# A change to a kernel

A Trainium2 kernel in raw Bass. Each change is traced through the code before it is run; then its result is given, and at the end why.

## The inputs

From the reference program:

~~~python
D_MODEL = 1024
BATCH = 1
SEQ = 512
DEPTH = 2
GRID_W = 64
CTX_LEN = 256
HEAD_DIM = 64
ROPE_THETA = 10000.0
Q_BLOCK = 128
RMS_EPS = 1e-6
H_A = 8
NOPE_A = 64
ROPE_A = 32
V_A = 64
Q_LORA = 384
KV_LORA = 256
H_B = 8
KV_B = 2
G_B = H_B // KV_B
AB_IN = Q_LORA + KV_LORA + ROPE_A + H_B * HEAD_DIM + 2 * KV_B * HEAD_DIM
AB_OUT = H_A * V_A + H_B * HEAD_DIM
H_C = 16
WIN_R = 8
WIN_C = 16
C_WIDTH = H_C * HEAD_DIM
N_GROUPS = 4
EXPERTS_PER_GROUP = 8
N_EXPERTS = N_GROUPS * EXPERTS_PER_GROUP
TOP_K = 2
D_EXPERT = 512
MOE_BLOCK = 128
N_EVEN = (DEPTH + 1) // 2
N_ODD = DEPTH // 2
RET_HEADS = 4
RET_HEAD_DIM = 128
RET_CHUNK = 128
DSA_HEADS = 8
DSA_HEAD_DIM = 64
DSA_PATTERNS = ((128, 1), (512, 4), (2048, 16))
DSA_BLOCK = 128
T5_BUCKETS = 32
T5_MAX_DIST = 2048
MLSTM_HEADS = 4
MLSTM_HEAD_DIM = 256
MLSTM_CHUNK = 128
MLSTM_CONV = 4
D_FF = 2816
FFN_CONV = 3
LN_EPS = 1e-5
DEEPNORM_ALPHA = (2.0 * DEPTH) ** 0.25
DEEPNORM_BETA = (8.0 * DEPTH) ** -0.25
N_ODD_2 = DEPTH // 2
def setup_inputs(seed=0):
    out = dict(first_inputs(seed))
    for name, value in second_inputs(seed + 1).items():
        if name != "x":
            out[name + "_2"] = value
    return out
def setup_inputs(seed=0):
    import zlib
    import numpy as np
    out = dict(_drawn_inputs(seed))
    spreads = {}
    factors = {'norm_mix': 2.919,
     'mla_q_norm': 5.634,
     'mla_kv_norm': 3.095,
     'gqa_q_norm': 6.619,
     'gqa_k_norm': 6.248,
     'na_rpb': 8.0,
     'moe_b_rg': 8.0,
     'moe_b_re': 4.073,
     'rel_bias_2': 6.45,
     'odd_conv_w_2': 5.348,
     'ffn_conv_b_2': 8.0}
    for name, (base, spread) in spreads.items():
        noise = np.random.default_rng([zlib.crc32(name.encode()), seed]).standard_normal(out[name].shape)
        drawn = base * np.exp(spread * noise) if base else spread * noise
        out[name] = __import__('jax').numpy.asarray(drawn.astype(out[name].dtype))
    for name, factor in factors.items():
        out[name] = (out[name] * factor).astype(out[name].dtype)
    return out
~~~

## The kernel

This version passes the check below. Parts that the changes do not touch are left out, as marked.

~~~python
import math
from contextlib import ExitStack
import numpy as np
import concourse.bass as bass
from concourse import mybir
F32 = mybir.dt.float32
F32R = mybir.dt.float32r
I32 = mybir.dt.int32
ACT = mybir.ActivationFunctionType
ALU = mybir.AluOpType
AX = mybir.AxisListType
PART = 128
BANK = 512
D = 1024
DC = D // PART
CTX, SEQ = 256, 512
TOK = CTX + SEQ
CTX_T, SEQ_T, TOK_T = CTX // PART, SEQ // PART, TOK // PART
LAT = slice(CTX, TOK)
DEPTH = 2
# ... lines 21 to 26 left out
H_C, WIN_R, WIN_C = 16, 8, 16
REL_R, REL_C = 2 * WIN_R - 1, 2 * WIN_C - 1
BAND_ROWS = PART
N_GROUPS, PER_GROUP, N_EXPERTS, D_EXPERT = 4, 8, 32, 512
EC = D_EXPERT // PART
SLOTS = 128
# ... lines 33 to 38 left out
FC = D_FF // PART
# ... lines 40 to 64 left out
    return np.repeat(ang.T, 2, axis=0).astype(np.float32)
# ... lines 66 to 121 left out
    def __init__(self, n, src, dst, gain, bias, sums, size, gated=None):
        self.gated = gated
        self.n, self.src, self.dst, self.gain, self.bias, self.sums, self.inv_n = n, src, dst, gain, bias, sums, 1.0 / size
class Load:
    def __init__(self, slot, source, ring, after):
        self.slot, self.source, self.ring, self.after = slot, source, ring, after
class Ready:
    def __init__(self, ahead):
        self.ahead, self.ring, self.after = ahead, None, None
class Product:
    def __init__(self, operands, shape, take, load, engine, finish):
        self.operands, self.shape, self.take, self.load, self.engine, self.finish = operands, shape, take, load, engine, finish
# ... lines 134 to 147 left out
        self.eng, self.sem, self.n = eng, sem, 0
# ... lines 149 to 163 left out
    def sem(name):
        sems.append(nc.alloc_semaphore(f"{tag}_{name}"))
        return sems[-1]
    return sb, ps, sem
def load_stage(nc, A, K, P):
    with ExitStack() as ctx:
        sb, ps, sem = scope(nc, ctx, "load")
# ... lines 171 to 173 left out
        const_in, tokens_in, rows_in = sem("const_in"), sem("tokens_in"), sem("rows_in")
# ... lines 175 to 258 left out
def conditioning_stage(nc, A, P):
    SLABS = 6 * D // BANK
    SLOTS_IN = 4
    TURNS = SLABS // SLOTS_IN
    with ExitStack() as ctx:
        sb, ps, sem = scope(nc, ctx, "ada")
        slab = [sb(f"slab{s}", [PART, DC, BANK]) for s in range(SLOTS_IN)]
        rows = sb("rows", [2, DEPTH, 6 * D])
        acc = [ps(f"acc{s}", [2, BANK]) for s in range(SLOTS_IN)]
# ... lines 268 to 321 left out
def norm_stage(nc, P, tag, jobs, eps, center=False, ahead=None):
    C = max(len(j.src) for j in jobs)
    with ExitStack() as ctx:
        sb, ps, sem = scope(nc, ctx, tag)
# ... lines 326 to 392 left out
def modulate_jobs(P, l, which, spans):
    return [NormJob(
        n=t.stop - t.start,
        src=[P.x[:, c, t] for c in range(DC)],
# ... lines 397 to 407 left out
    def __init__(self, slab, operands, shape, take, engine=None, finish=None):
        self.slab, self.operands, self.shape, self.take, self.engine, self.finish = slab, operands, shape, take, engine, finish
def split_stage(nc, P, tag, x, slabs, products, first, engines=("act", "dve"), banks=8):
    n_x = x.shape[-1]
    with ExitStack() as ctx:
        sb, ps, sem = scope(nc, ctx, tag)
# ... lines 414 to 431 left out
        def result(n):
# ... lines 433 to 499 left out
def product_stage(nc, P, tag, loads, products, engines=("act", "dve"), banks=8, ahead=None):
    with ExitStack() as ctx:
        sb, ps, sem = scope(nc, ctx, tag)
# ... lines 503 to 524 left out
        def result(n):
# ... lines 526 to 557 left out
        if "dve" in engines:
            @block.vector
            def _(dve):
                link = Link(dve, step)
                for n, p in enumerate(products):
                    if engine_of[n] == "dve":
                        dve.wait_ge(ready, n + 1)
                        p.take("dve", result(n), link).then_inc(taken["dve"], 1)
# ... lines 566 to 589 left out
def wide(t):
# ... lines 591 to 593 left out
def rope_stage(nc, P, tag, K, items, spread=None, also=None):
    with ExitStack() as ctx:
        sb, ps, sem = scope(nc, ctx, tag)
# ... lines 597 to 631 left out
        if spread:
            @block.scalar
            def _(act):
                act.wait_ge(rotated, len(items))
                for src, dst in spread:
                    nc.scalar.activation(dst, src, ACT.Copy).then_inc(copied, 1)
# ... lines 638 to 640 left out
        self.before = 0
# ... lines 642 to 650 left out
def attention_stage(nc, P, tag, runs, groups, n_keys, ahead=None):
# ... lines 652 to 662 left out
    with ExitStack() as ctx:
        sb, ps, sem = scope(nc, ctx, tag)
# ... lines 665 to 710 left out
        def _(pe):
            pe.sem_inc(turned_ready, 2)
# ... lines 713 to 725 left out
            def body(run, i, after, j):
# ... lines 727 to 750 left out
                for u in range(U):
# ... lines 752 to 755 left out
                    if waiting is not None:
# ... lines 757 to 767 left out
        def _(act):
            act.sem_inc(turned_taken, 1)
            act.sem_inc(mixed_taken, 2)
            if not biased:
                act.sem_inc(scores_free, 2)
            def exponent(run, i, u):
# ... lines 774 to 779 left out
                src = raised[u % 2] if biased else scores[u % 2]
# ... lines 781 to 783 left out
                if not biased:
                    act.wait_ge(exp_ready, n_tile + 1)
                    act.sem_inc(scores_free, 1)
            def body(run, i, after, j):
                n_turn = i + run.before
                def copy_turned(u):
# ... lines 790 to 793 left out
                    nc.scalar.activation(probs_t[s][g][:, 0:keys // PART, t * PART:(t + 1) * PART],
                                         turned[:, 0:keys].rearrange("p (c q) -> p c q", q=PART), ACT.Copy).then_inc(turned_taken, 1)
                def take(m):
# ... lines 797 to 799 left out
                    nc.scalar.activation(run.out(i, s, groups[g].tiles[0][0], n), mixed[m % 2][s * HEAD:(s + 1) * HEAD, 0:n],
                                         ACT.Copy).then_inc(mixed_taken, 1)
# ... lines 802 to 818 left out
        def _(dve):
            if biased:
                dve.sem_inc(scores_free, 2)
            dve.sem_inc(probs_ready, 2)
            def find_top(run, i, u):
# ... lines 824 to 828 left out
                src = scores[u % 2]
                if biased:
                    dve.wait_ge(probs_ready, n_turn * U + u + 1)
                    src = raised[u % 2]
# ... lines 833 to 843 left out
                    dve.sem_inc(scores_free, 1)
                nc.vector.tensor_reduce(top[:, u % 2:u % 2 + 1], src[:, 0:keys], AX.X, ALU.max, negate=True).then_inc(top_ready, 1)
# ... lines 846 to 861 left out
            for run in runs:
                for s in range(2):
                    if run.halves:
                        nc.vector.memset(run.q[s][run.own(1 - s), :], 0.0).then_inc(cleared, 1)
                    else:
                        dve.sem_inc(cleared, 1)
# ... lines 868 to 961 left out
        P.o = P.h
# ... lines 963 to 989 left out
    split_stage(nc, P, tag, o, slabs, products, first, engines=("dve",))
def extra_blocks(n_tok):
    return (2 * n_tok - 2) // SLOTS
BLOCKS_MAX = N_EXPERTS + extra_blocks(TOK)
def expert_stage(nc, A, K, P, l, first_tok):
    n_tok = TOK - first_tok
    NT = n_tok // PART
    EXTRA = extra_blocks(n_tok)
    BLOCKS = N_EXPERTS + EXTRA
    LOGITS = N_GROUPS + N_EXPERTS
    tag = f"moe{l}"
    with ExitStack() as ctx:
        sb, _, sem = scope(nc, ctx, tag)
        w_gate = [sb(f"w_gate{s}", [PART, DC, D_EXPERT]) for s in range(2)]
        w_up = [sb(f"w_up{s}", [PART, DC, D_EXPERT]) for s in range(2)]
        w_down = [sb(f"w_down{s}", [PART, EC, D]) for s in range(2)]
        slot_token = sb("slot_token", [SLOTS, BLOCKS], I32)
        row_of = sb("row_of", [PART, NT, 2], I32)
        weight = sb("weight", [PART, NT, 2])
        extra_expert = sb("extra_expert", [PART, EXTRA], I32)
        n_extra = sb("n_extra", [PART, 1], I32)
        wide_in = [sem(f"wide_in{s}") for s in range(2)]
        down_in = [sem(f"down_in{s}") for s in range(2)]
        def expert_weights(sp, s, e):
            sp.dma_start(w_gate[s][:], A["moe_w_gate"][l, e].rearrange("a (p c) n -> p (a c) n", c=DC)).then_inc(wide_in[s], 16)
            sp.dma_start(w_up[s][:], A["moe_w_up"][l, e].rearrange("a (p c) n -> p (a c) n", c=DC)).then_inc(wide_in[s], 16)
        def route():
            with ExitStack() as ctx:
# ... lines 1018 to 1029 left out
                before = sb("before", [PART, NT + 1, N_EXPERTS])
# ... lines 1031 to 1056 left out
                def _(sp):
# ... lines 1058 to 1060 left out
                    sp.dma_start(b_route[:, N_GROUPS:], A["moe_b_re"][l:l + 1, :].to_broadcast([PART, N_EXPERTS])).then_inc(consts_in, 16)
                    for name, t in (("earlier", earlier), ("count", count), ("token", token)):
                        sp.dma_start(t[:], K[name]).then_inc(consts_in, 16)
                    for t in range(NT):
                        sp.wait_ge(rows_act, t + 1)
                        sp.wait_ge(rows_dve, t + 1)
                        sp.dma_start(P.h_dram[t * PART:(t + 1) * PART, :], h_rows[:, t % ROWS]).then_inc(rows_out[t % ROWS], 16)
                    for s in range(2):
                        expert_weights(sp, s, bass.ds(s, 1))
                        sp.dma_start(w_down[s][:], rows_of(A["moe_w_down"][l, s])).then_inc(down_in[s], 16)
# ... lines 1071 to 1109 left out
                def _(act):
                    for t in range(NT):
# ... lines 1112 to 1114 left out
                        nc.scalar.activation(h_rows[:, t % ROWS, 0:BANK], turned[t % 2][:, 0:BANK], ACT.Copy).then_inc(rows_act, 1)
# ... lines 1116 to 1120 left out
                def _(dve):
                    for t in range(NT):
# ... lines 1123 to 1125 left out
                        nc.vector.tensor_copy(h_rows[:, t % ROWS, BANK:D], turned[t % 2][:, BANK:D]).then_inc(rows_dve, 1)
# ... lines 1127 to 1148 left out
                    first_largest(open_e[:], N_EXPERTS, 0, chosen[:, 0])
                    link(V.scalar_tensor_tensor(open_e[:], chosen[:, 0], 4 * MASKED, open_e[:], ALU.mult, ALU.add))
                    first_largest(open_e[:], N_EXPERTS, 1, chosen[:, 1])
# ... lines 1152 to 1166 left out
                    link(V.tensor_scalar(extra_of[:], counts, float(SLOTS), None, ALU.is_gt))
                    for j in range(2, (n_tok - 1) // SLOTS + 1):
                        link(V.scalar_tensor_tensor(extra_of[:], counts, float(SLOTS * j), extra_of[:], ALU.is_gt, ALU.add))
                    link(V.tensor_tensor_scan(blocks_after[:], P.ones[:, 0:N_EXPERTS], extra_of[:], 0.0, ALU.mult, ALU.add))
                    link(V.tensor_tensor(blocks_before[:], blocks_after[:], extra_of[:], ALU.subtract))
                    link(V.tensor_copy(n_extra[:], blocks_after[:, N_EXPERTS - 1:N_EXPERTS]))
                    link(V.tensor_tensor(ended[:], count[:, 0:EXTRA].unsqueeze(2).to_broadcast([PART, EXTRA, N_EXPERTS]),
                                         blocks_after[:].unsqueeze(1).to_broadcast([PART, EXTRA, N_EXPERTS]), ALU.is_ge))
                    link(V.tensor_reduce(extra_f[:], ended[:], AX.X, ALU.add))
                    link(V.tensor_scalar(extra_expert[:], extra_f[:], float(N_EXPERTS - 1), None, ALU.min))
                    for j in range(2):
                        link(V.tensor_tensor(work[:], chosen[:, j], ranks[:], ALU.mult))
                        link(V.tensor_reduce(rank[:, j, :], work[:], AX.X, ALU.add))
                        link(V.tensor_scalar(turn[:, j, :], rank[:, j, :], float(SLOTS), None, ALU.is_ge))
                        for m in range(2, (n_tok - 1) // SLOTS + 1):
                            link(V.scalar_tensor_tensor(turn[:, j, :], rank[:, j, :], float(SLOTS * m), turn[:, j, :], ALU.is_ge, ALU.add))
                        link(V.scalar_tensor_tensor(place[:, j, :], turn[:, j, :], -float(SLOTS), rank[:, j, :], ALU.mult, ALU.add))
                        link(V.tensor_tensor(work[:], chosen[:, j], blocks_before[:].unsqueeze(1).to_broadcast([PART, NT, N_EXPERTS]), ALU.mult))
                        link(V.tensor_reduce(block_of[:, j, :], work[:], AX.X, ALU.add))
                        link(V.scalar_tensor_tensor(block_of[:, j, :], block_of[:, j, :], float(N_EXPERTS - 1), turn[:, j, :], ALU.add, ALU.add))
                        link(V.tensor_tensor(block_of[:, j, :], block_of[:, j, :], index[:, j, :], ALU.subtract))
                        link(V.tensor_scalar(more[:, j, :], turn[:, j, :], 0.0, None, ALU.is_gt))
                        link(V.tensor_tensor(more[:, j, :], more[:, j, :], block_of[:, j, :], ALU.mult))
                        link(V.tensor_tensor(block_of[:, j, :], more[:, j, :], index[:, j, :], ALU.add))
                        link(V.scalar_tensor_tensor(row_of[:, :, j], block_of[:, j, :], float(SLOTS), place[:, j, :], ALU.mult, ALU.add))
                        dve.sem_inc(placed, 1)
                        for t in range(NT):
                            V.tensor_scalar(slot_hot[:, j, t, :], count[:, 0:SLOTS], place[:, j, t:t + 1], None, ALU.is_equal).then_inc(hot_ready, 1)
                    dve.wait_ge(slots_ready, 1)
                    V.tensor_copy(slot_token[:], slot_ps).then_inc(slots_taken, 1)
                    dve.wait_ge(slots_taken, 1)
        def blocks_run():
            with ExitStack() as ctx:
                sb, ps, sem = scope(nc, ctx, tag + "b")
                rows_in = [sb(f"rows_in{s}", [SLOTS, D]) for s in range(2)]
                token_now = [sb(f"token_now{s}", [SLOTS, 1], I32) for s in range(2)]
                feats = [sb(f"feats{s}", [PART, DC, SLOTS]) for s in range(2)]
                silu = [sb(f"silu{s}", [PART, EC, SLOTS]) for s in range(2)]
                hidden = [sb(f"hidden{s}", [PART, EC, SLOTS]) for s in range(2)]
                result = [sb(f"result{s}", [SLOTS, D]) for s in range(2)]
                HALF = DC // 2
                turned_lo, turned_hi = (ps(n, [PART, HALF, PART])[:, :, 0:SLOTS] for n in ("turned_lo", "turned_hi"))
                gate_ps = [ps(f"gate_ps{s}", [PART, EC, PART])[:, :, 0:SLOTS] for s in range(2)]
                up_ps = [ps(f"up_ps{s}", [PART, EC, PART])[:, :, 0:SLOTS] for s in range(2)]
                result_ps = ps("result_ps", [SLOTS, D])
                index_ready, index_seen = sem("index_ready"), sem("index_seen")
# ... lines 1213 to 1219 stand in the diff
                    by_chunk = rows_in[s][:].rearrange("t (p c) -> t c p", c=DC)
# ... lines 1221 to 1232 stand in the diff
                        for f in range(EC):
# ... lines 1234 to 1239 stand in the diff
                    def _(sp):
                        with sp.Fori(1, PAIRS) as i:
                            for s in range(2):
                                sp.wait_ge(wide_done, i * 2 + s - 1)
                                expert_weights(sp, s, bass.ds(i * 2 + s, 1))
# ... lines 1245 to 1250 stand in the diff
                            nc.gpsimd.tensor_copy(token_now[s][:], slot_token[:, s:s + 1]).then_inc(index_ready, 1)
                            pool.wait_ge(index_ready, s + 1)
                            nc.gpsimd.indirect_dma_start(rows_in[s][:], None, P.h_dram[0:n_tok, :],
                                                         bass.IndirectOffsetOnAxis(ap=token_now[s][:], axis=0)).then_inc(gathered[s], 16)
                        with pool.Fori(0, PAIRS) as i:
                            for s in range(2):
                                pool.wait_ge(turned_ready, i * 2 + s + 1)
                                nc.gpsimd.tensor_copy(token_now[s][:], slot_token[:, bass.ds(i * 2 + s + 2, 1)]).then_inc(index_ready, 1)
                                pool.wait_ge(index_ready, i * 2 + s + 3)
                                pool.sem_inc(index_seen, 1)
                                nc.gpsimd.indirect_dma_start(rows_in[s][:], None, P.h_dram[0:n_tok, :],
                                                             bass.IndirectOffsetOnAxis(ap=token_now[s][:], axis=0)).then_inc(gathered[s], 16)
                        for s in range(2):
                            pool.wait_ge(gathered[s], PAIRS * 16 + 16)
                    @block.tensor
                    def _(pe):
                        pe.wait_ge(gathered[0], 16)
                        turn_rows(0).then_inc(turned_ready, 1)
                        with pe.Fori(0, PAIRS) as i:
                            for s in range(2):
                                e = i * 2 + s
# ... lines 1272 to 1278 stand in the diff
                                pe.wait_ge(hidden_ready, e + 1)
                                pe.wait_ge(result_act, e + 1)
                                pe.wait_ge(result_dve, e + 1)
                                down_products(s).then_inc(result_ready, 1)
                    @block.scalar
                    def _(act):
                        act.sem_inc(result_act, 1)
                        for s in range(2):
                            act.sem_inc(stored[s], 16)
                        act.wait_ge(turned_ready, 1)
                        nc.scalar.activation(feats[0][:, 0:HALF, :], turned_lo, ACT.Copy).then_inc(feats_act, 1)
# ... lines 1290 to 1296 stand in the diff
                                act.wait_ge(result_ready, e + 1)
                                act.wait_ge(stored[s], i * 16 + 16)
                                nc.scalar.activation(result[s][:, 0:BANK], result_ps[:, 0:BANK], ACT.Copy).then_inc(result_act, 1)
                                act.wait_ge(result_act, e + 2)
                                act.wait_ge(result_dve, e + 2)
                                act.dma_start(P.y_dram[bass.ds(e * SLOTS, SLOTS), :], result[s][:]).then_inc(stored[s], 16)
                        for s in range(2):
                            act.wait_ge(stored[s], PAIRS * 16 + 16)
                    @block.vector
                    def _(dve):
                        dve.sem_inc(result_dve, 1)
                        dve.wait_ge(turned_ready, 1)
                        nc.vector.tensor_copy(feats[0][:, HALF:DC, :], turned_hi).then_inc(feats_dve, 1)
                        with dve.Fori(0, PAIRS) as i:
# ... lines 1311 to 1316 stand in the diff
                                dve.wait_ge(result_ready, e + 1)
                                dve.wait_ge(stored[s], i * 16 + 16)
# ... lines 1319 to 1390 stand in the diff
                picked = [[sb(f"picked{n}{j}", [PART, D]) for j in range(2)] for n in range(2)]
                mixed = [sb(f"mixed{n}", [PART, D]) for n in range(2)]
                row_now = sb("row_now", [PART, NT, 2, 1], I32)
                turned = [ps(f"turned{n}", [PART, DC, PART]) for n in range(2)]
                picked_in = [P.pool_sems[l][3 + n] for n in range(2)]
                halved, mixed_ready, turned_ready, added = sem("halved"), sem("mixed_ready"), sem("turned_ready"), sem("added")
                block = ctx.enter_context(nc.Block())
                @block.gpsimd
                def _(pool):
                    for t in range(NT):
                        if t >= 2:
                            pool.wait_ge(mixed_ready, t - 1)
                        for j in range(2):
                            nc.gpsimd.indirect_dma_start(picked[t % 2][j][:], None, P.y_dram[0:BLOCKS * SLOTS, :],
                                                         bass.IndirectOffsetOnAxis(ap=row_of[:, t, j:j + 1], axis=0)).then_inc(picked_in[t % 2], 16)
                @block.tensor
                def _(pe):
                    for t in range(NT):
                        pe.wait_ge(mixed_ready, t + 1)
                        if t >= 2:
                            pe.wait_ge(added, (t - 1) * DC)
                        for c in range(DC):
                            last = nc.tensor.transpose(turned[t % 2][:, c, :], mixed[t % 2][:, c * PART:(c + 1) * PART], P.ident[:])
                        last.then_inc(turned_ready, 1)
                @block.vector
                def _(dve):
                    def mix(t):
                        dve.wait_ge(picked_in[t % 2], 32 * (t // 2 + 1))
                        if t >= 2:
                            dve.wait_ge(turned_ready, t - 1)
# ... lines 1421 to 1436 left out
        probe(nc, f"route{l}", [slot_token[:], row_of[:], weight[:], extra_expert[:], n_extra[:]])
        blocks_run()
        combine()
def clear_rows(P, sp):
    cols = P.zero.shape[-1]
    zero = P.zero[0:SLOTS].unsqueeze(1).to_broadcast([SLOTS, D // cols, cols])
    for b in range(N_EXPERTS, BLOCKS_MAX):
        sp.dma_start(P.y_dram[b * SLOTS:(b + 1) * SLOTS, :].rearrange("p (a b) -> p a b", b=cols), zero).then_inc(P.rows_cleared, 16)
CLEARED = 16 * (BLOCKS_MAX - N_EXPERTS)
# ... lines 1446 to 1450 left out
        sb, ps, sem = scope(nc, ctx, tag)
# ... lines 1452 to 1479 left out
def neighbourhood_mixer(nc, A, K, P, q, first, ahead):
    with ExitStack() as ctx:
# ... lines 1482 to 1485 left out
        for n in range(3 * D // HALF_SLAB):
            part, at = divmod(n, D // HALF_SLAB)
# ... lines 1488 to 1492 left out
            elif part == 1:
                feature_slab(nc, products, n, lambda j, at=at: k[:, 2 * at + j, :], wide(TOK))
# ... lines 1495 to 1526 left out
        HALF = H_C // 2
        for part in range(2):
            with ExitStack() as low:
                sb, _, _ = scope(nc, low, f"win{part}")
                table = sb("table", [PART, GRID_W, HALF, REL_R - 1])
                window_tables(nc, A, K, P, f"tab{part}", rpb_cols, slice(part * HALF, (part + 1) * HALF), table)
                pair0 = part * HALF // 2
                def source(i, s):
                    return (q[s * HEAD:(s + 1) * HEAD, bass.ds(i + pair0, 1), :],
                            v[:, :, bass.ds((i + pair0) * 2 * HEAD + s * HEAD, HEAD)])
                def keys(i, s):
                    return k[:, bass.ds(i + pair0, 1), :]
                def out(i, s, q0, n):
                    return q[s * HEAD:(s + 1) * HEAD, bass.ds(i + pair0, 1), q0:q0 + n]
                def bias(i, s, t):
                    j0 = REL_R // 2 - 1 - 2 * t
                    rows = table[:, :, bass.ds(i * 2 + s, 1), j0:j0 + ROWS].rearrange("p c a r -> p (a r) c")
                    return [(0, CTX, None), (CTX, SEQ, rows)]
                attention_stage(nc, P, f"attn_n{part}", [HeadPairs(PART, True, HALF // 2, source, keys, out, bias)], groups, TOK,
# ... lines 1546 to 1557 left out
def retention_stage(nc, K, P, q, k, v, y):
    with ExitStack() as ctx:
        sb, ps, sem = scope(nc, ctx, "ret")
# ... lines 1561 to 1563 left out
        acc = [ps(f"acc{n}", [PART, BANK]) for n in range(2)]
# ... lines 1565 to 1601 left out
        def _(act):
            for h in range(RET_H):
                act.wait_ge(acc_ready, (h + 1) * SEQ_T)
                nc.scalar.activation(y[:, h, :], acc[h % 2][:], ACT.Copy).then_inc(taken, 1)
def distance_tables(nc, A, K, P, table):
    SPAN = SEQ + PART
    with ExitStack() as ctx:
        sb, ps, sem = scope(nc, ctx, "dist")
# ... lines 1610 to 1612 left out
        acc = [ps(f"acc{n}", [PART, 2, BANK]) for n in range(2)]
# ... lines 1614 to 1642 left out
        def _(dve):
# ... lines 1644 to 1646 left out
            for h in range(DSA_H):
# ... lines 1648 to 1650 left out
                nc.vector.tensor_copy(rows[h % 2][:], acc[h % 2][:].rearrange("p b n -> p (b n)")[:, 0:SPAN]).then_inc(rows_ready, 1)
# ... lines 1652 to 1707 left out
        sb, ps, sem = scope(nc, ctx, "gates")
# ... lines 1709 to 1767 left out
def memory_stage(nc, K, P, q, k, v, gate_o, key_log, minus_top, floor, ahead):
    DCH = ML_D // PART
    with ExitStack() as ctx:
        sb, ps, sem = scope(nc, ctx, "mem")
# ... lines 1772 to 1778 left out
        acc = [[ps(f"acc{n}{e}", [PART, BANK]) for e in range(DCH + 1)] for n in range(2)]
        future_in, masked_ready, decay_ready, scores_ready = sem("future_in"), sem("masked_ready"), sem("decay_ready"), sem("scores_ready")
        weighted_ready, acc_ready, step, done = sem("weighted_ready"), sem("acc_ready"), sem("step"), sem("done")
# ... lines 1782 to 1788 left out
        def _(pe):
# ... lines 1790 to 1798 left out
            for n in range(N):
# ... lines 1800 to 1803 left out
                if h >= 2 and b == 0:
                    pe.wait_ge(done, (h - 1) * DCH)
# ... lines 1806 to 1822 left out
        def _(dve):
# ... lines 1824 to 1832 left out
            for n in range(N):
# ... lines 1834 to 1842 left out
                if b == SEQ_T - 1:
# ... lines 1844 to 1847 left out
                    for e in range(DCH):
                        link(V.tensor_tensor(part[e][:], acc[h % 2][e][:], size[:], ALU.mult))
                        V.tensor_tensor(P.o[:, h * DCH + e, LAT], part[e][:], gate_o[:, h * DCH + e, :], ALU.mult).then_inc(done, 1)
# ... lines 1851 to 1887 left out
def ffn_stage(nc, A, P, l, first):
# ... lines 1889 to 1891 left out
    with ExitStack() as ctx:
        sb, _, sem = scope(nc, ctx, tag)
        hidden = sb("hidden", [PART, FC, SEQ])
# ... lines 1895 to 1898 left out
        w_down = A["ffn_w_down_2"][l]
        with ExitStack() as up:
# ... lines 1901 to 1905 left out
            gate_ps = [ps(f"gate_ps{s}", [PART, BANK]) for s in range(2)]
            up_ps = [ps(f"up_ps{s}", [PART, BANK]) for s in range(2)]
            slab_in = [sem(f"slab_in{s}") for s in range(2)]
            acc_ready, conv_step, silu_ready, hidden_ready = sem("acc_ready"), sem("conv_step"), sem("silu_ready"), sem("hidden_ready")
# ... lines 1910 to 1913 left out
            def _(sp):
                first.wait(sp)
                for s in range(2):
                    sp.sem_inc(slab_in[s], 32)
# ... lines 1918 to 1922 left out
                for n, at in enumerate((0, (FC - 1) * PART)):
                    sp.dma_start(ends[:, n, :], w_down[at:at + PART, :]).then_inc(ends_in, 16)
                for s in range(RING):
                    sp.dma_start(down[s][:], w_down[(1 + s) * PART:(2 + s) * PART, :]).then_inc(down_in[s], 16)
            @block.tensor
            def _(pe):
                for c in range(DC):
                    pe.wait_ge(x_split, c + 1)
                with pe.Fori(0, PAIRS) as i:
                    for s in range(2):
                        pe.wait_ge(w_split, i * 2 + s + 1)
                        pe.wait_ge(hidden_ready, i * 2 + s + 1)
# ... lines 1935 to 1940 left out
            def _(dve):
                V = nc.vector
                dve.sem_inc(hidden_ready, 2)
# ... lines 1944 to 1949 left out
                def process(s, i):
# ... lines 1951 to 1954 left out
                    V.tensor_scalar(mixed[s][:], gate_ps[s][:], col(taps + (FFN_CONV - 1) * FC), col(shift), ALU.mult, ALU.add).then_inc(conv_step, 1)
# ... lines 1956 to 1959 left out
                    dve.wait_ge(silu_ready, j + 1)
                    V.tensor_tensor(hidden[:, bass.ds(j, 1), :], mixed[s][:].unsqueeze(1), up_ps[s][:].unsqueeze(1), ALU.mult).then_inc(hidden_ready, 1)
# ... lines 1962 to 1976 left out
            def _(act):
                with act.Fori(0, PAIRS) as i:
                    for s in range(2):
                        act.wait_ge(conv_step, i * 2 * FFN_CONV + (s + 1) * FFN_CONV)
                        nc.scalar.activation(mixed[s][:], mixed[s][:], ACT.Silu).then_inc(silu_ready, 1)
        with ExitStack() as last:
            sb, ps, sem = scope(nc, last, tag + "d")
            TURNS = (FC - 2) // RING
            acc = [ps(f"acc{c}", [PART, BANK]) for c in range(DC)]
# ... lines 1986 to 1990 left out
            def _(sp):
                with sp.Fori(1, TURNS) as i:
                    for s in range(RING):
                        sp.wait_ge(split_done, (i * RING + s + 2 - RING) * 2)
                        sp.dma_start(down[s][:], w_down[bass.ds((i * RING + s + 1) * PART, PART), :]).then_inc(down_in[s], 16)
            @block.tensor
            def _(pe):
                pe.sem_inc(acc_step, 2)
# ... lines 1999 to 2012 left out
            def _(dve):
                V = nc.vector
                def split(slot, j, weights, rows):
                    dve.wait_ge(acc_step, j + 1)
                    V.tensor_copy(w_hi[slot][:], weights).then_inc(rounded, 1)
                    V.tensor_copy(h_hi[slot][:].unsqueeze(1), rows).then_inc(rounded, 1)
                    dve.wait_ge(rounded, j * 2 + 2)
                    V.tensor_tensor(w_lo[slot][:], weights, w_hi[slot][:].bitcast(F32), ALU.subtract).then_inc(split_done, 1)
# ... lines 2021 to 2030 left out
                for c in range(DC):
                    x = P.x[:, c, LAT]
                    V.scalar_tensor_tensor(x, x, ALPHA, acc[c][:], ALU.mult, ALU.add).then_inc(taken, 1)
def store_stage(nc, P, out):
    with ExitStack() as ctx:
        sb, ps, sem = scope(nc, ctx, "store")
# ... lines 2037 to 2039 left out
        stored = [sem(f"stored{n}") for n in range(2)]
# ... lines 2041 to 2083 left out
        sem = ctx.enter_context(nc.semaphore("dbg"))
# ... lines 2085 to 2092 left out
def build(nc, A, K, out):
    with ExitStack() as ctx:
        sb, _, _ = scope(nc, ctx, "all")
        P = Place(col=param_columns())
        P.x = sb("x", [PART, DC, TOK])
        P.h = sb("h", [PART, DC, TOK])
        P.cols = sb("cols", [PART, len(PARAM_BLOCKS) * PART])
        P.cond = sb("cond", [PART, DC, 2])
        P.mod = sb("mod", [PART, DEPTH, 6 * DC, 2])
        P.scale = sb("scale", [PART, DEPTH, 2, DC, 2])
        P.gq_gain = sb("gq_gain", [PART, 1])
        P.eps = sb("eps", [PART, 2])
        P.ident, P.ones, P.half_ones = (sb(n, [PART, PART]) for n in ("ident", "ones", "half_ones"))
        P.ahead = sb("ahead", [PART, DC, BANK])
        P.ahead_in, P.ahead_loads = nc.alloc_semaphore("ahead_in"), 0
        P.zero, P.rows_cleared = sb("zero", [PART, 128]), nc.alloc_semaphore("rows_cleared")
        P.h_dram = nc.dram_tensor("h_rows", [TOK, D], F32, kind="Internal").ap()
        P.t_dram = nc.dram_tensor("t_rows", [DSA_H, PART * (SEQ + PART)], F32, kind="Internal").ap()
        P.y_dram = nc.dram_tensor("y_rows", [BLOCKS_MAX * SLOTS, D], F32, kind="Internal").ap()
        P.pool_sems = [[nc.alloc_semaphore(f"pool{l}_{n}") for n in range(5)] for l in range(DEPTH)]
# ... lines 2113 to 2169 left out
def kernel(**inputs):
# ... lines 2171 to 2173 left out
    arrays, A, K = {}, {}, {}
# ... lines 2175 to 2181 left out
    result = run_bass_kernel_spmd(nc, [arrays], core_ids=[0])
    return result.results[0]["out"]
~~~

## The check

Each version is built for the chip and then run in the instruction-level simulator with its race detector on. The run must end, and the outputs must be finite and agree with the reference within bounds. A version can fail by a data race, a semaphore race, a deadlock, NaN or inf, wrong values, a read of memory that it has not written, or a refusal by the build. The simulator fills memory that was never written with NaN and refuses most reads of bytes that still belong to an earlier tile.

## Change 1, to the kernel above

~~~diff
--- before.py
+++ after.py
@@ -1213,7 +1213,9 @@
                 gathered = [P.pool_sems[l][s] for s in range(2)]
                 stored = [sem(f"stored{s}") for s in range(2)]
                 turned_ready, feats_act, feats_dve = sem("turned_ready"), sem("feats_act"), sem("feats_dve")
-                wide_done, silu_ready, hidden_ready, result_ready = sem("wide_done"), sem("silu_ready"), sem("hidden_ready"), sem("result_ready")
+                gate_done, wide_done = sem("gate_done"), sem("wide_done")
+                silu_ready, hidden_ready, result_ready = sem("silu_ready"), sem("hidden_ready"), sem("result_ready")
+                x_weights = sem("x_weights")
                 result_act, result_dve = sem("result_act"), sem("result_dve")
                 PAIRS = N_EXPERTS // 2
                 def turn_rows(s):
@@ -1221,12 +1223,11 @@
                     for c in range(DC):
                         last = nc.tensor.transpose((turned_lo, turned_hi)[c // HALF][:, c % HALF, :], by_chunk[:, c, :], P.ident[0:SLOTS, 0:SLOTS])
                     return last
-                def wide_products(s):
-                    for acc, w in ((gate_ps, w_gate), (up_ps, w_up)):
-                        for f in range(EC):
-                            for c in range(DC):
-                                last = nc.tensor.matmul(acc[s][:, f, :], w[s][:, c, f * PART:(f + 1) * PART], feats[s][:, c, :],
-                                                        start=c == 0, stop=c == DC - 1)
+                def wide_products(acc, w, s):
+                    for f in range(EC):
+                        for c in range(DC):
+                            last = nc.tensor.matmul(acc[s][:, f, :], w[s][:, c, f * PART:(f + 1) * PART], feats[s][:, c, :],
+                                                    start=c == 0, stop=c == DC - 1)
                     return last
                 def down_products(s):
                     for half in range(2):
@@ -1234,6 +1235,11 @@
                             last = nc.tensor.matmul(result_ps[:, half * BANK:(half + 1) * BANK], hidden[s][:, f, :],
                                                     w_down[s][:, f, half * BANK:(half + 1) * BANK], start=f == 0, stop=f == EC - 1)
                     return last
+                def extra_weights(sp, i):
+                    e = nc.sync.value_load(extra_expert[0:1, bass.ds(i, 1)], min_val=0, max_val=N_EXPERTS - 1)
+                    for w, src in ((w_gate, "moe_w_gate"), (w_up, "moe_w_up")):
+                        sp.dma_start(w[0][:], A[src][l, bass.ds(e, 1)].rearrange("a (p c) n -> p (a c) n", c=DC)).then_inc(x_weights, 16)
+                    sp.dma_start(w_down[0][:], A["moe_w_down"][l, bass.ds(e, 1)].rearrange("a (c p) n -> p (a c) n", p=PART)).then_inc(x_weights, 16)
                 with ExitStack() as main:
                     block = main.enter_context(nc.Block())
                     @block.sync
@@ -1245,6 +1251,10 @@
                                 sp.wait_ge(result_ready, i * 2 + s - 1)
                                 sp.dma_start(w_down[s][:], A["moe_w_down"][l, bass.ds(i * 2 + s, 1)].rearrange(
                                     "a (c p) n -> p (a c) n", p=PART)).then_inc(down_in[s], 16)
+                        n = nc.sync.value_load(n_extra[0:1, 0:1], min_val=0, max_val=EXTRA)
+                        with sp.If(n > 0):
+                            sp.wait_ge(result_ready, N_EXPERTS - 1)
+                            extra_weights(sp, 0)
                     @block.gpsimd
                     def _(pool):
                         for s in range(2):
@@ -1272,7 +1282,8 @@
                                 pe.wait_ge(feats_act, e + 1)
                                 pe.wait_ge(feats_dve, e + 1)
                                 pe.wait_ge(wide_in[s], i * 32 + 32)
-                                wide_products(s).then_inc(wide_done, 1)
+                                wide_products(gate_ps, w_gate, s).then_inc(gate_done, 1)
+                                wide_products(up_ps, w_up, s).then_inc(wide_done, 1)
                                 pe.wait_ge(gathered[1 - s], i * 16 + 16 * (s + 1))
                                 turn_rows(1 - s).then_inc(turned_ready, 1)
                                 pe.wait_ge(down_in[s], i * 16 + 16)
@@ -1290,7 +1301,7 @@
                         with act.Fori(0, PAIRS) as i:
                             for s in range(2):
                                 e = i * 2 + s
-                                act.wait_ge(wide_done, e + 1)
+                                act.wait_ge(gate_done, e + 1)
                                 nc.scalar.activation(silu[s][:], gate_ps[s], ACT.Silu).then_inc(silu_ready, 1)
                                 act.wait_ge(turned_ready, e + 2)
                                 nc.scalar.activation(feats[1 - s][:, 0:HALF, :], turned_lo, ACT.Copy).then_inc(feats_act, 1)
@@ -1311,6 +1322,7 @@
                             for s in range(2):
                                 e = i * 2 + s
                                 dve.wait_ge(silu_ready, e + 1)
+                                dve.wait_ge(wide_done, e + 1)
                                 nc.vector.tensor_tensor(hidden[s][:], silu[s][:], up_ps[s], ALU.mult).then_inc(hidden_ready, 1)
                                 dve.wait_ge(turned_ready, e + 2)
                                 nc.vector.tensor_copy(feats[1 - s][:, HALF:DC, :], turned_hi).then_inc(feats_dve, 1)
@@ -1319,72 +1331,82 @@
                                 nc.vector.tensor_copy(result[s][:, BANK:D], result_ps[:, BANK:D]).then_inc(result_dve, 1)
                 with ExitStack() as extra:
                     sb, ps, sem = scope(nc, extra, tag + "x")
-                    x_weights, x_stored, x_done = sem("weights"), sem("stored"), sem("done")
-                    x_gathered = P.pool_sems[l][2]
+                    x_stored, x_gathered = sem("stored"), P.pool_sems[l][2]
                     x_index, x_turned, x_act, x_dve = sem("index"), sem("turned"), sem("act"), sem("dve")
-                    x_wide, x_silu, x_hidden, x_result = sem("wide"), sem("silu"), sem("hidden"), sem("result")
+                    x_gate, x_wide, x_silu, x_hidden, x_result = sem("gate"), sem("wide"), sem("silu"), sem("hidden"), sem("result")
+                    x_result_act, x_result_dve = sem("result_act"), sem("result_dve")
                     block = extra.enter_context(nc.Block())
+                    def each_block(eng, engine, further, finish):
+                        n = engine.value_load(n_extra[0:1, 0:1], min_val=0, max_val=EXTRA)
+                        with eng.If(n > 0):
+                            if finish is not None:
+                                finish(0)
+                        with eng.If(n > 1):
+                            with eng.Fori(1, EXTRA) as i:
+                                with eng.If(n > i):
+                                    further(i)
+                                    if finish is not None:
+                                        finish(i)
                     @block.sync
                     def _(sp):
-                        n = nc.sync.value_load(n_extra[0:1, 0:1], min_val=0, max_val=EXTRA)
-                        with sp.Fori(0, EXTRA) as i:
-                            with sp.If(n > i):
-                                e = nc.sync.value_load(extra_expert[0:1, bass.ds(i, 1)], min_val=0, max_val=N_EXPERTS - 1)
-                                for w, src, form in ((w_gate, "moe_w_gate", "a (p c) n -> p (a c) n"), (w_up, "moe_w_up", "a (p c) n -> p (a c) n")):
-                                    sp.dma_start(w[0][:], A[src][l, bass.ds(e, 1)].rearrange(form, c=DC)).then_inc(x_weights, 16)
-                                sp.dma_start(w_down[0][:], A["moe_w_down"][l, bass.ds(e, 1)].rearrange("a (c p) n -> p (a c) n", p=PART)).then_inc(x_weights, 16)
-                                sp.wait_ge(x_act, i * 2 + 2)
-                                sp.wait_ge(x_dve, i * 2 + 2)
-                                sp.dma_start(P.y_dram[bass.ds((i + N_EXPERTS) * SLOTS, SLOTS), :], result[0][:]).then_inc(x_stored, 16)
-                                sp.wait_ge(x_stored, i * 16 + 16)
-                                sp.sem_inc(x_done, 1)
+                        def further(i):
+                            sp.wait_ge(x_result, i)
+                            extra_weights(sp, i)
+                        each_block(sp, nc.sync, further, None)
                     @block.gpsimd
                     def _(pool):
-                        pool.sem_inc(x_done, 1)
-                        n = nc.gpsimd.value_load(n_extra[0:1, 0:1], min_val=0, max_val=EXTRA)
-                        with pool.Fori(0, EXTRA) as i:
-                            with pool.If(n > i):
-                                pool.wait_ge(x_done, i + 1)
-                                nc.gpsimd.tensor_copy(token_now[0][:], slot_token[:, bass.ds(i + N_EXPERTS, 1)]).then_inc(x_index, 1)
-                                pool.wait_ge(x_index, i + 1)
-                                pool.sem_inc(index_seen, 1)
-                                nc.gpsimd.indirect_dma_start(rows_in[0][:], None, P.h_dram[0:n_tok, :],
-                                                             bass.IndirectOffsetOnAxis(ap=token_now[0][:], axis=0)).then_inc(x_gathered, 16)
+                        def further(i):
+                            pool.wait_ge(x_turned, i - 1)
+                            nc.gpsimd.tensor_copy(token_now[0][:], slot_token[:, bass.ds(i + N_EXPERTS, 1)]).then_inc(x_index, 1)
+                            pool.wait_ge(x_index, i)
+                            pool.sem_inc(index_seen, 1)
+                            nc.gpsimd.indirect_dma_start(rows_in[0][:], None, P.h_dram[0:n_tok, :],
+                                                         bass.IndirectOffsetOnAxis(ap=token_now[0][:], axis=0)).then_inc(x_gathered, 16)
+                        each_block(pool, nc.gpsimd, further, None)
                     @block.tensor
                     def _(pe):
-                        n = nc.tensor.value_load(n_extra[0:1, 0:1], min_val=0, max_val=EXTRA)
-                        with pe.Fori(0, EXTRA) as i:
-                            with pe.If(n > i):
-                                pe.wait_ge(x_gathered, i * 16 + 16)
-                                turn_rows(0).then_inc(x_turned, 1)
-                                pe.wait_ge(x_weights, i * 48 + 48)
-                                pe.wait_ge(x_act, i * 2 + 1)
-                                pe.wait_ge(x_dve, i * 2 + 1)
-                                wide_products(0).then_inc(x_wide, 1)
-                                pe.wait_ge(x_hidden, i + 1)
-                                down_products(0).then_inc(x_result, 1)
+                        def further(i):
+                            pe.wait_ge(x_gathered, i * 16)
+                            turn_rows(0).then_inc(x_turned, 1)
+                            pe.wait_ge(x_act, i)
+                            pe.wait_ge(x_dve, i)
+                            pe.wait_ge(x_result_act, i)
+                            pe.wait_ge(x_result_dve, i)
+                        def finish(i):
+                            pe.wait_ge(x_weights, i * 48 + 48)
+                            wide_products(gate_ps, w_gate, 0).then_inc(x_gate, 1)
+                            wide_products(up_ps, w_up, 0).then_inc(x_wide, 1)
+                            pe.wait_ge(x_hidden, i + 1)
+                            down_products(0).then_inc(x_result, 1)
+                        each_block(pe, nc.tensor, further, finish)
                     @block.scalar
                     def _(act):
-                        n = nc.scalar.value_load(n_extra[0:1, 0:1], min_val=0, max_val=EXTRA)
-                        with act.Fori(0, EXTRA) as i:
-                            with act.If(n > i):
-                                act.wait_ge(x_turned, i + 1)
-                                nc.scalar.activation(feats[0][:, 0:HALF, :], turned_lo, ACT.Copy).then_inc(x_act, 1)
-                                act.wait_ge(x_wide, i + 1)
-                                nc.scalar.activation(silu[0][:], gate_ps[0], ACT.Silu).then_inc(x_silu, 1)
-                                act.wait_ge(x_result, i + 1)
-                                nc.scalar.activation(result[0][:, 0:BANK], result_ps[:, 0:BANK], ACT.Copy).then_inc(x_act, 1)
+                        def further(i):
+                            act.wait_ge(x_turned, i)
+                            nc.scalar.activation(feats[0][:, 0:HALF, :], turned_lo, ACT.Copy).then_inc(x_act, 1)
+                        def finish(i):
+                            act.wait_ge(x_gate, i + 1)
+                            nc.scalar.activation(silu[0][:], gate_ps[0], ACT.Silu).then_inc(x_silu, 1)
+                            act.wait_ge(x_result, i + 1)
+                            nc.scalar.activation(result[0][:, 0:BANK], result_ps[:, 0:BANK], ACT.Copy).then_inc(x_result_act, 1)
+                            act.wait_ge(x_result_act, i + 1)
+                            act.wait_ge(x_result_dve, i + 1)
+                            act.dma_start(P.y_dram[bass.ds((i + N_EXPERTS) * SLOTS, SLOTS), :], result[0][:]).then_inc(x_stored, 16)
+                            act.wait_ge(x_stored, i * 16 + 16)
+                        each_block(act, nc.scalar, further, finish)
                     @block.vector
                     def _(dve):
-                        n = nc.vector.value_load(n_extra[0:1, 0:1], min_val=0, max_val=EXTRA)
-                        with dve.Fori(0, EXTRA) as i:
-                            with dve.If(n > i):
-                                dve.wait_ge(x_turned, i + 1)
-                                nc.vector.tensor_copy(feats[0][:, HALF:DC, :], turned_hi).then_inc(x_dve, 1)
-                                dve.wait_ge(x_silu, i + 1)
-                                nc.vector.tensor_tensor(hidden[0][:], silu[0][:], up_ps[0], ALU.mult).then_inc(x_hidden, 1)
-                                dve.wait_ge(x_result, i + 1)
-                                nc.vector.tensor_copy(result[0][:, BANK:D], result_ps[:, BANK:D]).then_inc(x_dve, 1)
+                        def further(i):
+                            dve.wait_ge(x_turned, i)
+                            nc.vector.tensor_copy(feats[0][:, HALF:DC, :], turned_hi).then_inc(x_dve, 1)
+                            dve.wait_ge(x_stored, i * 16)
+                        def finish(i):
+                            dve.wait_ge(x_silu, i + 1)
+                            dve.wait_ge(x_wide, i + 1)
+                            nc.vector.tensor_tensor(hidden[0][:], silu[0][:], up_ps[0], ALU.mult).then_inc(x_hidden, 1)
+                            dve.wait_ge(x_result, i + 1)
+                            nc.vector.tensor_copy(result[0][:, BANK:D], result_ps[:, BANK:D]).then_inc(x_result_dve, 1)
+                        each_block(dve, nc.vector, further, finish)
         def combine():
             with ExitStack() as ctx:
                 sb, ps, sem = scope(nc, ctx, tag + "c")
~~~

### Trace

1. Hunks in order.
- Names: adds `gate_done` and `x_weights` in the `b` scope.
- `wide_products` now takes `(acc, w, s)` and covers one PSUM tensor.
- `extra_weights(sp, i)` loads `w_gate[0]`, `w_up[0]`, `w_down[0]`, adding 48 to `x_weights`.
- Main sync: after the loop, `If(n > 0)`, a wait on `result_ready`, then `extra_weights(sp, 0)`.
- Main PE: gate products signal `gate_done`, up products signal `wide_done`.
- Main act waits on `gate_done`; main dve adds a wait on `wide_done`.
- Extra block: rewritten through `each_block`, with block 0 peeled. It no longer gathers or turns block 0. The store moves from sync to act, with new `x_gate`, `x_result_act`, `x_result_dve`; `x_done` is gone.

2. PSUM. `gate_ps[s]` is [128, 4, 128] fp32 = 2048 bytes per partition, one bank. Turned tiles take 2 banks, gate 2, up 2, result 2: eight. Act now reads `gate_ps[s]` while PE writes `up_ps[s]`. Do they share a bank? No, each is its own full-bank tensor. The Trainium skill's PSUM page makes collisions a matter of bank and quadrant, so this overlap is clean. Each f group starts with `start=c == 0` and ends its eight matmuls before the next group starts, so cleared written-bits hurt no open sum.

3. Main loop, act side. At e=0 `gate_done` reaches 1, and act writes `silu[0]`. At e=2 act writes `silu[0]` again on `gate_done >= 3`. Could dve still read the `silu[0]` of e=0? PE passed `hidden_ready >= 2` before the down products of e=1, hence before the gate products of e=2. The read at e=0 is finished. At e=31, `gate_done >= 32` is exactly the last increment. `gate_ps[s]` is rewritten two experts later, behind the same `hidden_ready`, which itself follows `silu_ready`.

4. Main loop, dve side. Does dve touch `up_ps` too early, now that silu starts before the up products? The new `dve.wait_ge(wide_done, e + 1)` stands directly before the multiply. `hidden[s]` at e is free because dve already passed `result_ready >= e-1` for the earlier user.

5. Main sync weights in the loop: `wait_ge(wide_done, i*2+s-1)`, for i=1, s=0: 1. `wide_done` now comes only from the last up matmul, while `w_gate` is also overwritten. The tensor engine page states that matmuls complete in program order, so the gate reads ended before that increment.

6. Early extra weights. Slot 0's last main user is e=30 (i=15, s=0). `result_ready >= N_EXPERTS - 1` = 31 is the increment of e=30's down products. Those waited for hidden 31, itself after wide 31. All three buffers are free. Does the load for e=30 still fly? PE waited `wide_in[0] >= 15*32+32 = 512` and `down_in[0] >= 256` before reading, so it landed. Expert 31 uses slot 1, untouched by the new load. `n_extra` and `extra_expert` were written in `route()`, where the dve chain ends in waits and its block closes before this one.

7. `x_weights` crosses from one block to the next. It was made with the outer `sem` of the `b` scope, before `sb, ps, sem` is rebound, and the DMA destinations belong to the expert stage. PE in the extra block waits for 48 before reading. The route block also leaves weight loads in flight for a later `wide_in` wait. With n=0 neither increments nor waits occur.

8. Does `feats[0]` hold block 32 at the peeled `finish(0)`? Pool at i=15, s=0 copies column 15*2+0+2 = 32 and gathers into `rows_in[0]`, bringing `gathered[0]` to 16+256 = 272. PE at e=31, s=1 waits `gathered[0] >= 15*16+32 = 272`, then runs `turn_rows(0)`. Act and dve wait `turned_ready >= 33` and write both halves of `feats[0]`. The gate and up products of e=31 read `feats[1]`, and after these copies nothing overwrites `feats[0]` before `finish(0)`. Block 32 is extra index 0, matching `extra_expert[0]` and the store at row 32*128. The main block ends before the extra one starts, replacing the removed x_act and x_dve waits for index 0.

9. Extra loop, i=1. Pool: `x_turned >= 0`; token copy of column 33; `x_index >= 1`; gather brings `x_gathered` to 16. `rows_in[0]` was last read by the e=31 turn, in the closed block. PE after `finish(0)`: `x_gathered >= 16`, turn, `x_turned` = 1, then `x_act`, `x_dve`, `x_result_act`, `x_result_dve` each >= 1. Act and dve supply the first two in `further(1)` and the last two in `finish(0)`. Is there a cycle? Act reaches `further(1)` after its store, which needs only both result halves; dve waits `x_stored >= 16` after its feats copy. No cycle closes. Sync: `x_result >= 1`, then weights to 96; PE waits 96.

10. i=2: pool waits `x_turned >= 1`, which implies gather 1 landed, so `token_now[0]` and `rows_in[0]` are both free. PE's second turn follows `x_act >= 1` and `x_dve >= 1`, so the turned banks are free. Act writes `feats[0]` on `x_turned >= 2`; that turn is issued after the products of block 1, so their reads ended. Last trip for 768 tokens: EXTRA = 1534//128 = 11, i=10: weights 528, `x_gathered` 160, `x_stored` 176, column 42 of 43. For 512 tokens EXTRA = 7, also above 1.

11. `result[0]`: act rewrites its half after its own `x_stored` wait; dve after `x_stored >= i*16`. For block 0, main act's `stored[s] >= 272` closes it, since the seed is 16 and each slot stores 16 times. The store waits both `x_result_act` and `x_result_dve`, the former covering act's own write. `result_ps` is reused only after both copies. Act issuing a plain DMA is legal.

12. Shared increments: `x_weights` batches i-1 and i cannot mix, since sync waits `x_result >= i` and that follows PE's full-batch wait. Index 0 comes from the main block, index 1 waits for `finish(0)`.

13. Build matters. Sync and pool get an `If(n > 0)` with an empty body, and an If sits inside a Fori inside an If. Whether the builder objects is not visible. Semaphore names differ by scope tag. No SBUF is added. The row-clearing wait is not in the printed extra code before or after, so moving the store to act removes none.

14. Weighing: no unordered access or unmet wait was found. The riskiest new access is the early overwrite of weight slot 0, closed by `sp.wait_ge(result_ready, N_EXPERTS - 1)`; next is the reuse of `feats[0]`, closed by the e=31 turn. The remaining doubt is builder handling of nested or empty Ifs. The forecast is that this version passes.

Verdict before the run: it passes the check (chance of passing: 87 in 100).

### Result

The version passed the check.

## Why change 1 passed

A near version failed with a semaphore race:

~~~text
SemaphoreRace: Pool (I-5525) clears semaphore 239:moe0x_stored from 16 to 0 but is not ordered after these increments of it, which may then land after it:
  Activation (I-5419) (incremented it to 16)
~~~

From that version to this one:

~~~diff
--- before.py
+++ after.py
@@ -1385,5 +1385,4 @@
                             act.wait_ge(x_turned, i)
                             nc.scalar.activation(feats[0][:, 0:HALF, :], turned_lo, ACT.Copy).then_inc(x_act, 1)
-                            act.wait_ge(x_stored, i * 16)
                         def finish(i):
                             act.wait_ge(x_gate, i + 1)
@@ -1394,4 +1393,5 @@
                             act.wait_ge(x_result_dve, i + 1)
                             act.dma_start(P.y_dram[bass.ds((i + N_EXPERTS) * SLOTS, SLOTS), :], result[0][:]).then_inc(x_stored, 16)
+                            act.wait_ge(x_stored, i * 16 + 16)
                         each_block(act, nc.scalar, further, finish)
                     @block.vector
~~~

The change could most easily break at the end of the extra block, where the last store to `P.y_dram` has no later iteration to wait for it. `act.wait_ge(x_stored, i * 16 + 16)` stands directly after `act.dma_start(...)` in `finish(i)`, so every store is awaited, including the one of block 0 when `further` never runs.

The near version instead had `act.wait_ge(x_stored, i * 16)` in `further(i)`. That covers only the preceding store. The message shows `moe0x_stored` cleared by Pool from 16 to 0, unordered after an increment by Activation to 16. That value fits a run with one extra block: `finish(0)` stores, and no `further` follows on act or dve (likely, since n is not printed).

The message states the rule: a clear must be ordered after the increments. The DMA page adds that only the full 16 means that the data has landed. The removed sync code had its own `sp.wait_ge(x_stored, i * 16 + 16)`, which protected the version before. The same wait also lets act rewrite its half of `result[0]`; the dve half is held by `dve.wait_ge(x_stored, i * 16)` in its `further(i)`.

On a chip. No chip run of this version is shown, and a pass in the simulator leaves that open.

The trace in hindsight. The forecast was right. Steps 8 to 11 decided it by tracing the peeled block 0, the feature reuse and the store. Step 11 cites act's "own `x_stored` wait", but only for the reuse of `result[0]`; no step asks who awaits the last store before its semaphore is cleared, which is the near version's fault. Step 10 does count the final value, 176. The pass settles step 13's doubt about empty and nested `If` bodies for this builder. Step 13's remark on the row-clearing wait holds for the extra code, which the diff prints in full; where that wait stands is not printed.

To carry over. When a DMA store moves to another engine inside a conditional loop, check that the last store, and the only store when one iteration runs, is awaited in full before the scope's semaphores are cleared; a wait placed at the next iteration misses it.
